# A change to a kernel

A Trainium2 kernel in raw Bass. Each change is traced through the code before it is run; then its result is given, and at the end why.

## The inputs

From the reference program:

~~~python
D_MODEL = 1024
BATCH = 1
SEQ = 512
DEPTH = 2
D_MLSTM = D_MODEL
N_MLSTM_HEADS = 4
MLSTM_HEAD_DIM = D_MLSTM // N_MLSTM_HEADS
D_CONV = D_MODEL
N_CONV_GROUPS = 8
D_MIX = D_MLSTM + D_CONV
D_IN_PROJ = 2 * D_MLSTM + 2 * D_CONV
MLSTM_CONV_K = 4
CONFORMER_CONV_K = 31
CHUNK = 128
D_FF = 4 * D_MODEL
N_ADA = 6
EPS = 1e-6
DEPTH_2 = 1
HEAD_DIM = 64
A_HEADS = 8
A_KV_HEADS = 2
IDX_HEADS = 8
IDX_DIM = 64
TOPK_MAX = 256
B_HEADS = 8
B_KV_HEADS = 2
WINDOW = 128
Q_BLOCK = 128
D_FF_2 = 4 * D_MODEL
ROPE_THETA = 10000.0
RMS_EPS = 1e-6
LN_EPS = 1e-6
A_Q = A_HEADS * HEAD_DIM
A_KV = A_KV_HEADS * HEAD_DIM
IDX_Q = IDX_HEADS * IDX_DIM
B_Q = B_HEADS * HEAD_DIM
B_KV = B_KV_HEADS * HEAD_DIM
SPLIT_SIZES = (A_Q, A_KV, A_KV, IDX_Q, IDX_DIM, IDX_HEADS, B_Q, B_KV, B_KV, D_MODEL, D_MODEL)
D_IN = sum(SPLIT_SIZES)
_drawn_inputs = setup_inputs
def setup_inputs(seed=0):
    out = dict(first_inputs(seed))
    for name, value in second_inputs(seed + 1).items():
        if name != "x":
            out[name + "_2"] = value
    return out
def setup_inputs(seed=0):
    import zlib
    import numpy as np
    out = dict(_drawn_inputs(seed))
    spreads = {}
    factors = {'b_conv_m': 4.332,
     'g_mh': 3.299,
     'b_dw': 3.629,
     'b_cn': 6.398,
     'attn_norm_w_2': 5.682,
     'idx_k_norm_w_2': 8.0,
     'idx_k_norm_b_2': 8.0,
     'sinks_2': 33.28,
     'mlp_norm_w_2': 3.331,
     'final_norm_w_2': 8.011}
    for name, (base, spread) in spreads.items():
        noise = np.random.default_rng([zlib.crc32(name.encode()), seed]).standard_normal(out[name].shape)
        drawn = base * np.exp(spread * noise) if base else spread * noise
        out[name] = __import__('jax').numpy.asarray(drawn.astype(out[name].dtype))
    for name, factor in factors.items():
        out[name] = (out[name] * factor).astype(out[name].dtype)
    return out
~~~

## The kernel

This version passes the check below. Parts that the changes do not touch are left out, as marked.

~~~python
from contextlib import ExitStack
import numpy as np
import concourse.bass as bass
from concourse import mybir
ALU = mybir.AluOpType
ACT = mybir.ActivationFunctionType
F32 = mybir.dt.float32
F32R = mybir.dt.float32r
P = 128
T = 512
D = 1024
NT = D // P
LAYERS = 2
HEADS = 4
BLK = T // P
FF = 4
# ... lines 17 to 27 left out
KC = 4
CW = 256
AHEAD = 3
EARLY = 6
I_GLU, I_XM, I_V, I_Q, I_K, I_GATE, I_Z, I_OUT, I_FF = 0, 16, 24, 26, 28, 30, 32, 40, 56
FF_CHUNKS = 16
LAYER_CHUNKS = I_FF + FF * FF_CHUNKS
GATE_CHUNKS = (I_GATE, I_GATE + 1)
# ... lines 36 to 42 stand in the diff
PARAM_DMAS = 15
class Signal:
    def __init__(self, sem, layer=0, group=0):
        self.sem, self.layer, self.group = sem, layer, group
class Place:
    def __init__(self, layer=0, group=None):
        self.layer, self.group = layer, group
    def value(self, signal, n):
        v = n
        if signal.layer:
            v = self.layer * signal.layer + v
        if signal.group and self.group is not None:
            v = self.group * signal.group + v
        return v
class Steps:
# ... lines 58 to 63 left out
    def wait(self, n=None):
        v = self.n if n is None else n
        for register, per in self.loops:
            v = register * per + v
        self.eng.wait_ge(self.sem, v)
# ... lines 69 to 76 left out
class Region:
    def __init__(self, tensors, starts):
        self.tensors, self.starts = tensors, starts
    def __getitem__(self, at):
        rows, columns = at
        k = max(k for k in range(len(self.tensors)) if self.starts[k] <= columns.start)
        start = self.starts[k]
        assert columns.stop <= self.starts[k + 1]
        return self.tensors[k][rows, columns.start - start:columns.stop - start]
# ... lines 86 to 89 left out
class Plan:
# ... lines 91 to 95 left out
    def chunk(self, tiles, finished=()):
        for at, n in finished:
            self.tile[n] = self.used[-1] + at + 1
# ... lines 99 to 130 left out
    plan = Plan(GATE_CHUNKS)
# ... lines 132 to 151 left out
LAYER = layer_plan()
# ... lines 153 to 155 left out
SELECTED = float(np.float32(-3e38))
# ... lines 157 to 184 left out
    plan = Plan(width={CHUNK_OF[2]: NT * IK})
# ... lines 186 to 202 left out
def program(nc, w, out):
    ctx = ExitStack()
    with ctx:
# ... lines 206 to 211 left out
        SLOT = NT * T
        HEAD_ROOM, ROWS_ROOM = 256, 248
        AROW, XROW = T + CONV_C - 1, T + CONV_M - 1
        SA, SB_, SC, SD = 0, SLOT, 2 * SLOT, 3 * SLOT
        SE = SD + NT * AROW
        SF = SE + NT * XROW + ROWS_ROOM
        SG, SH = SF + SLOT, SF + 2 * SLOT
# ... lines 219 to 226 left out
        def tile(slot, t, n=T):
# ... lines 228 to 230 left out
        with nc.sbuf_tensor("ring_f", [P, RING, KC, CW], F32) as ring_f:
# ... lines 232 to 245 left out
        mod = [sb(f"mod{l}", [P, 48]) for l in range(LAYERS)]
# ... lines 247 to 266 left out
        PB = [ps(f"product{i}") for i in range(4)]
# ... lines 268 to 340 left out
        first_loaded = [Signal(sem(f"first_ada_loaded{k}")) for k in range(ADA_GLU)]
# ... lines 342 to 346 left out
        ada_loaded = [Signal(sem(f"ada_loaded{b}"), 0, 16 * ADA_GROUP) for b in range(2)]
        ada_used = Signal(sem("ada_used"), 0, ADA_GROUP)
        ada_summed = Signal(sem("ada_summed"), 0, ADA_GROUP)
        ada_cols = Signal(sem("ada_columns"), 0, ADA_GROUP)
# ... lines 351 to 423 left out
        relu_ready = Signal(sem("relu_ready"), 8 * FF, 8)
        fh_ready = Signal(sem("hidden_high"), 8 * FF, 8)
        fs_ready = Signal(sem("hidden_split"), 8 * FF, 8)
# ... lines 427 to 473 left out
        def whole(slot, n):
            return slot.rearrange("p k c -> p (k c)")[:, 0:n]
        def params_bank(layer):
            return PM[3] if layer else PB[0]
# ... lines 478 to 489 left out
        def gained_square(b, t):
            return tile(SB_ if b else SC, t)
        def cross(b, k):
            return tile(SA if b else SD, k)
        def wait(eng, place, signal, n):
            eng.wait_ge(signal.sem, place.value(signal, n))
# ... lines 496 to 512 left out
        def _(sp):
# ... lines 514 to 516 left out
            def load(plan, i, src, dst=None):
                wait_used(sp, place, plan, i - RING)
                settled(sp)
                slot = ring_f[:, chunk_slot(i), :, :]
                sp.dma_start(slot if dst is None else dst(slot), src).then_inc(loaded[chunk_slot(i)].sem, 16)
            def load_pair(plan, i, matrix, row, col, between=None):
                for kh in range(2):
                    load(plan, i + kh, rows_of(matrix(row + kh * KC * P, col)))
                    if kh == 0 and between is not None:
                        between()
            def load_quad(plan, i, matrices, row, cols_, between=lambda n: None):
                for kh in range(2):
# ... lines 529 to 550 stand in the diff
                            load(plan, i0 + 8 + 4 * h + c, rows_of(second(g * D + 2 * P * c, h * T)),
                                 lambda slot: whole(slot, 2 * T).rearrange("p (k c) -> p k c", k=2))
                    return
                for p in range(4):
                    load_pair(plan, i0 + 8 + 2 * p, lambda r, c: second(r, c), g * D, p * CW,
                              (lambda: group_ada(2)) if p == 3 else None)
                    if p == 1:
                        group_ada(1)
            def load_first(unit):
                for b in range(2):
                    src = w["w_ada"][0, b * 4 * P:(b + 1) * 4 * P, unit_cols(unit)]
                    sp.dma_start(ada_raw(FIRST_RAW[unit], b), rows_of(src)).then_inc(first_loaded[unit].sem, 16)
            sp.dma_start(c_rows, w["c"][0].rearrange("(t p) -> t p", p=P)).then_inc(c_loaded.sem, 16)
            for s in range(BLK):
                sp.dma_start(x_rows[:, s, :], w["x"][0, s * P:(s + 1) * P, :]).then_inc(x_loaded.sem, 16)
            def load_params(l):
                vectors = [("b_ada", V_BADA), ("g_pre_mix", V_GPREM), ("g_post_mix", V_GPOSTM),
                           ("g_pre_mlp", V_GPREF), ("g_post_mlp", V_GPOSTF), ("b_conv_m", V_BCM),
                           ("g_mh", V_GMH), ("b_dw", V_BDW), ("g_cn", V_GCN), ("b_cn", V_BCN)]
                def param(dst, src):
                    sp.dma_start(dst, src).then_inc(params_loaded.sem, 16)
                for name, at in vectors:
                    src = w[name][l].rearrange("(t p) -> t p", p=P)
                    param(rows[l][at:at + src.shape[0], 0, :], src)
                param(rows[l][0:32, 1, :], w["w_conv_m"][l].rearrange("k (t p) -> (k t) p", p=P))
                for r, k0, k1, at in ((1, 0, 12, 32), (2, 12, 28, 0), (3, 28, CONV_C, 0)):
                    param(rows[l][at:at + (k1 - k0) * NT, r, :],
                          w["w_dw"][l, k0:k1].rearrange("k (t p) -> (k t) p", p=P))
                param(bgate, w["b_gates"][l].rearrange("(g a) -> g a", a=1))
            for l in range(LAYERS):
                place = Place(l)
                def w_in(r, c):
                    return w["w_in"][l, r:r + KC * P, c:c + CW]
                if l == 0:
                    wait(sp, place, consts, 1)
# ... lines 586 to 591 left out
                def whole_unit(k, freed_by=None):
                    if l == 0:
                        if freed_by is not None:
                            wait(sp, place, ada_summed, freed_by + 2)
# ... lines 596 to 598 left out
                if l == 0:
                    wait(sp, place, root_ready, 1)
                whole_unit(5)
                for p in range(1, 4):
                    load_pair(LAYER, I_GLU + 4 * p, w_in, 0, 3 * D + p * CW)
                    if p == 2:
                        whole_unit(7, 5)
                    load_pair(LAYER, I_GLU + 4 * p + 2, w_in, 0, 2 * D + p * CW)
                    if p == 1:
                        whole_unit(6, 4)
                for p in range(4):
                    load_pair(LAYER, I_XM + 2 * p, w_in, 0, p * CW)
                for i0, name in ((I_V, "w_v"), (I_Q, "w_q"), (I_K, "w_k")):
                    for c in range(2):
                        load(LAYER, i0 + c, w[name][l, 2 * c:2 * c + 2].rearrange("h (k p) e -> p (h k) e", p=P))
                for c, (r0, r1) in enumerate(((0, 2048), (2048, 3072))):
                    n = (r1 - r0) // T
                    load(LAYER, I_GATE + c,
                         w["w_gates"][l, r0:r1, :].rearrange("(a p h) g -> p a (h g)", p=P, h=HEADS),
                         lambda slot: gate_weights(slot, n))
                for p in range(4):
                    load_pair(LAYER, I_Z + 2 * p, w_in, 0, D + p * CW)
                def w_out(r, c):
                    return w["w_out"][l, r:r + KC * P, c:c + CW]
                for p in range(4):
                    load_pair(LAYER, I_OUT + 2 * p, w_out, D, p * CW)
                for p in range(4):
                    load_pair(LAYER, I_OUT + 8 + 2 * p, w_out, 0, p * CW)
                    if l == 0:
                        if p == 0:
# ... lines 629 to 641 stand in the diff
                def rows(r, c):
                    return w["w_in_2"][0, r:r + KC * P, c:c + n]
                return rows
            for r, name in enumerate(("attn_norm_w_2", "mlp_norm_w_2")):
                sp.dma_start(rows_2[r * NT:(r + 1) * NT, :],
                             w[name][0].rearrange("(t p) -> t p", p=P)).then_inc(params_2.sem, 16)
            sp.dma_start(idx_gain, w["idx_k_norm_w_2"][0].rearrange("(g a) -> g a", a=1)).then_inc(params_2.sem, 16)
            sp.dma_start(idx_move, w["idx_k_norm_b_2"][0].rearrange("(g a) -> g a", a=1)).then_inc(params_2.sem, 16)
            sp.dma_start(sink_row, w["sinks_2"]).then_inc(params_2.sem, 16)
            load_quad(SECOND, 0, w_in_2(CW), 0, (PROJ[0][0], PROJ[1][0]))
            for p, (col, n) in enumerate(PROJ):
                if p < 2:
                    pass
                elif n == CW:
                    load_pair(SECOND, CHUNK_OF[p], w_in_2(n), 0, col)
                else:
                    load(SECOND, CHUNK_OF[p], rows_of(w["w_in_2"][0, :, col:col + n]),
                         lambda slot: whole(slot, NT * n).rearrange("p (k c) -> p k c", k=NT))
                if p == 1:
                    for q in range(4):
                        sp.dma_start(C4[q * 32:(q + 1) * 32, :], w["rope_cos"][:, :]).then_inc(rope_loaded.sem, 16)
                        sp.dma_start(S4[q * 32:(q + 1) * 32, :], w["rope_sin"][:, :]).then_inc(rope_loaded.sem, 16)
            for c, (b, p) in enumerate(BRANCHES):
                src = w[("w_branch_a_2", "w_branch_b_2")[b]][0, :, p * CW:(p + 1) * CW]
                load(SECOND, J_BRANCH + c, rows_of(src))
            for p in range(4):
                load_pair(SECOND, J_OUT + 2 * p, lambda r, c: w["w_out_2"][0, r:r + KC * P, c:c + CW], 0, p * CW)
            sp.dma_start(final_gain, w["final_norm_w_2"].partition_broadcast(P)).then_inc(rope_loaded.sem, 16)
            with sp.Fori(0, FF) as g:
                place = Place(LAYERS, g)
                load_group(SECOND, J_FF,
                           lambda r, c: w["w_up_2"][0, r:r + KC * P, bass.ds(c, CW)],
                           lambda r, c: w["w_down_2"][0, bass.ds(r, 2 * P), c:c + T], g)
            for s in range(BLK):
                for e in range(2):
                    sp.wait_ge(out_ready[e].sem, s + 1)
                sp.dma_start(out[0, s * P:(s + 1) * P, :], out_rows[:, s, :]).then_inc(stored, 16)
            sp.wait_ge(stored, 16 * BLK)
        @block.gpsimd
        def _(pool):
# ... lines 682 to 698 left out
            pool.sem_inc(ada_used.sem, 1)
            pool.sem_inc(ada_summed.sem, 1)
            for b in range(4):
                pool.sem_inc(taken[b].sem, 1)
            def low_part(place, plan, i):
                if i in plan.plain:
                    return
                n = plan.width.get(i, KC * CW)
# ... lines 707 to 794 left out
        def _(act):
# ... lines 796 to 822 left out
            def output_stats(place, b, slot, gain, ready, weights):
                for t in range(NT):
# ... lines 825 to 827 left out
                    act.activation(out_square(b, t), tile(slot, t), ACT.Square).then_inc(y_sq.sem, 1)
                    if t < CHAINED:
                        act.activation(gained_square(b, t), tile(slot, t), ACT.Square, scale=gain(t)).then_inc(yg_sq.sem, 1)
# ... lines 831 to 851 left out
            def mlp_group(place, plan, ahead, i0, o0, stats=None, last=None):
                for t in range(NT):
                    ahead.of(place, i0 + t, last)
                    wait_done(act, place, plan, o0 + t)
                    if t >= 2:
                        wait_taken(act, place, o0 + t - 2)
                    act.activation(sqt[:, t % 2, :], bank(o0 + t)[:], ACT.Relu).then_inc(relu_ready.sem, 1)
                    if t:
                        hidden_high(place, o0, t - 1)
                hidden_high(place, o0, NT - 1)
                if stats is None:
                    ahead.of(place, i0 + FF_CHUNKS - 1 + EARLY - AHEAD, last)
                else:
                    def weights(t):
                        ahead.of(place, i0 + NT + t, last)
                    stats(lambda t: wait_taken(act, place, o0 + NT + t), weights)
            def hidden_high(place, o0, t):
                wait_taken(act, place, o0 + t)
# ... lines 870 to 873 left out
            class Taps:
                def __init__(self):
                    self.made = 0
                def first(self, place):
                    for t in range(TAP_TILE, TAP_TILE + SHARES):
                        wait_taken(act, place, o_glua(t))
                        act.activation(tile(SC, t), gated(t, 0, T), ACT.Identity, bias=cols[:, V_BDW + t:V_BDW + t + 1],
                                       scale=cols[:, V_WDW + t:V_WDW + t + 1]).then_inc(tap_first.sem, 1)
                def make(self, place, n):
                    for u in range(self.made, min(self.made + n, TAPS)):
# ... lines 884 to 886 left out
                        at = V_WDW + k * NT + t
                        act.activation(tap[u % 4], gated(t, k, T), ACT.Identity,
                                       scale=cols[:, at:at + 1]).then_inc(tap_ready.sem, 1)
# ... lines 890 to 900 left out
            def first_rows_out(k):
                wait(act, Place(), ada_used, k + 2)
                if k >= 2:
                    wait(act, Place(), ada_cols, k - 1)
                act.activation(first_rows[k % 2], PM[0 if k % 2 == 0 else 3][:], ACT.Copy).then_inc(ada_summed.sem, 1)
            for l in range(LAYERS):
# ... lines 907 to 942 left out
                wait(act, place, ada_summed, 1 + (ADA_GLU if l == 0 else 2 * ADA_UNITS))
                for t in range(NT):
# ... lines 945 to 951 left out
                    act.activation(tile_r(SG, t), bank(o)[:], ACT.Copy).then_inc(xmh_ready.sem, 1)
# ... lines 953 to 956 left out
                for hd in range(HEADS):
# ... lines 958 to 966 left out
                    for t in (2 * hd, 2 * hd + 1):
                        wait(act, place, xc_ready, t + 1)
                        act.activation(tile_r(SG, t), tile(SF, t), ACT.Copy).then_inc(xch_ready.sem, 1)
# ... lines 970 to 976 left out
                for hd in range(HEADS):
                    ahead.of(place, I_K + hd // 2)
                    wait_done(act, place, LAYER, O_K + 2 * hd + 1)
                    for t in (2 * hd, 2 * hd + 1):
                        o = O_K + t
                        act.activation(tile(SG, t), bank(o)[:], ACT.Copy).then_inc(taken[o % 4].sem, 1)
                    taps.make(place, 2)
                for j in range(8):
# ... lines 985 to 988 left out
                    for half, signal in ((0, vhalf_ready), (1, taken[o % 4])):
                        hd = 2 * (j % 2) + half
                        at = j // 2 * HEADS + hd
                        act.activation(vtok[:, j // 2, hd * 2 * P:(hd + 1) * 2 * P], bank(o)[:, half * 2 * P:(half + 1) * 2 * P],
                                       ACT.Copy, accum_out=v_sums[:, at:at + 1]).then_inc(signal.sem, 1)
# ... lines 994 to 1040 left out
                def head_squares(h):
                    for e in range(2):
                        t = 2 * h + e
                        wait_taken(act, place, o_head(h, e))
                        act.activation(head_square(t), tile(SG, t), ACT.Square).then_inc(sqn_ready.sem, 1)
# ... lines 1046 to 1255 left out
            def square_sums(k, s, part, signal):
                at = s % 2 * D // 2 if part.shape[1] < D else 0
# ... lines 1258 to 1280 left out
        def _(dve):
            steps = Steps(dve, dve_sem)
            pending = []
            def ada_take():
                while pending:
                    place, k, dst = pending.pop()
                    wait(dve, place, ada_cols, k + 1)
                    settled(dve)
                    steps.did(dve.tensor_copy(dst, PM[1][:, 0:4]))
            def ada_unit(place, k, dst, slot=SG):
                wait(dve, place, ada_summed, k + 1)
                for b in range(2):
                    if k < ADA_GLU:
                        wait(dve, place, first_loaded[k], 32)
                    else:
                        wait(dve, place, ada_loaded[b], 16 * (k + 1 - ADA_GLU))
                    for kk in range(4):
                        c_col = cact[:, 4 * b + kk:4 * b + kk + 1]
                        if b and kk == 3:
                            ada_take()
                        if b + kk:
                            if kk:
                                steps.wait()
                            else:
                                wait(dve, place, ada_used, k + 2)
                            ins = dve.scalar_tensor_tensor(ada_acc[:] if b and kk == 3 else PM[0][:], ada_raw(slot, b)[:, kk, :],
                                                           c_col, PM[0][:], ALU.mult, ALU.add)
                        else:
                            ins = dve.tensor_scalar(PM[0][:], ada_raw(slot, b)[:, kk, :], c_col, None, ALU.mult)
                        if kk < 3:
                            steps.did(ins)
                        elif b == 0:
                            ins.then_inc(ada_used.sem, 1)
                        else:
                            ins.then_inc(ada_summed.sem, 1)
                pending.append((place, k, dst))
# ... lines 1317 to 1364 left out
            def residual_beside(place, b, t):
                if t > CHAINED:
                    wait(dve, place, cross_ready, 3 * b + t - CHAINED + 1)
                elif t:
                    steps.wait()
                steps.did(dve.tensor_copy(PM[2][:], X[:, t, :]))
            def gain_columns(b, dst):
                steps.wait()
                g = scale[:, dst * NT + CHAINED:(dst + 1) * NT]
                steps.did(dve.tensor_tensor(one_gain[:, b, :, 1], g, g, ALU.mult))
            def boundary(place, b, slot, n, gain, gain_next, move):
                sums, beside = PM[3], PB[2]
                v, q, u = (beside[:, k * BLK:(k + 1) * BLK] for k in range(3))
# ... lines 1378 to 1380 left out
                def scaled(t):
                    steps.did(dve.tensor_tensor(passing(t), tile(slot, t), rb_out, ALU.mult))
# ... lines 1383 to 1389 left out
                def low(t):
                    wait(dve, following, hh_ready, 8 * n + t + 1)
                    if move is not None:
                        ins = dve.scalar_tensor_tensor(tile_r(SB_, t), passing(t), move(t), tile_r(SA, t).bitcast(F32),
                                                       ALU.add, ALU.subtract)
                    else:
                        ins = dve.tensor_tensor(tile_r(SB_, t), passing(t), tile_r(SA, t).bitcast(F32), ALU.subtract)
                    ins.then_inc(hs_ready.sem, 1)
                following = Place(place.layer + b)
# ... lines 1399 to 1431 left out
            def hidden(place, o0, k0):
                def low(t):
                    wait(dve, place, fh_ready, k0 + t + 1)
                    dve.tensor_tensor(tile_r(SD, t), va[:, t % 2, :], tile_r(SC, t).bitcast(F32),
                                      ALU.subtract).then_inc(fs_ready.sem, 1)
                for t in range(NT):
                    wait(dve, place, relu_ready, k0 + t + 1)
                    if t >= 2:
                        wait(dve, place, fs_ready, k0 + t - 1)
                    dve.scalar_tensor_tensor(va[:, t % 2, :], bank(o0 + t)[:], 0.0, sqt[:, t % 2, :],
                                             ALU.max, ALU.mult).then_inc(taken[(o0 + t) % 4].sem, 1)
# ... lines 1443 to 1450 stand in the diff
                    if between is not None and t % 2 == 0:
                        between(t // 2)
                    o = o0 + NT + t
                    if first is not None:
                        first(t)
                    wait_done(dve, place, plan, o)
                    dve.tensor_tensor(tile(SE, t), bank(o)[:], tile(SE, t), ALU.add).then_inc(taken[o % 4].sem, 1)
                    if final is not None:
                        wait_taken(dve, place, o)
                        final(t)
            def conv_pair(place, t0, taps, weight, src, dst, bias, signal, counted, begin=0, end=None, beside={}):
                end = taps if end is None else end
                steps.wait()
                for k in range(begin, end):
                    if k in beside:
                        beside[k]()
                    for t in (t0, t0 + 1):
                        wk = cols[:, weight + k * NT + t:weight + k * NT + t + 1]
                        running = PM[2 + t % 2][:]
                        sum_in = tile(dst, t) if k == begin else running
# ... lines 1471 to 1473 left out
                        else:
                            if k > begin:
# ... lines 1476 to 1483 left out
            def long_conv(place, t0, begin=0, end=CONV_C, beside={}):
                conv_pair(place, t0, CONV_C, V_WDW, gated, SC, lambda t: cols[:, V_BDW + t:V_BDW + t + 1], cv_ready,
                          conv_count(t0 + 1), begin, end, beside)
# ... lines 1487 to 1492 left out
            for at in (80, 120):
                steps.wait()
                steps.did(dve.tensor_tensor(gate_pick, gate_pick, ident[:, at:at + 8], ALU.add))
            steps.did(dve.tensor_tensor(row_pick[:], ident[:, 0:8], ident[:, 32:40], ALU.add))
            for at in (64, 96):
                steps.wait()
                steps.did(dve.tensor_tensor(row_pick[:], row_pick[:], ident[:, at:at + 8], ALU.add))
            dve.wait_ge(c_act.sem, 1)
            def take_params(place):
                wait(dve, place, cols_done, 1)
                steps.wait()
                src, cols = params_bank(place.layer), param_cols[place.layer]
# ... lines 1505 to 1514 left out
            for l in range(LAYERS):
                place = Place(l)
                md, cols = mod[l], param_cols[l]
                def pre_mixer(md, cols):
                    steps.wait()
                    steps.did(dve.tensor_tensor(md[:, 0:16], md[:, 0:16], cols[:, V_BADA:V_BADA + 16], ALU.add))
                    steps.wait()
                    steps.did(dve.scalar_tensor_tensor(scale[:, 0:NT], md[:, 8:16], 1.0, cols[:, V_GPREM:V_GPREM + NT],
                                                       ALU.add, ALU.mult))
                    steps.did(dve.tensor_copy(shift[:, 0:NT], md[:, 0:NT]))
                def add_bias(a, b):
                    steps.wait()
                    steps.did(dve.tensor_tensor(md[:, a:b], md[:, a:b], cols[:, V_BADA + a:V_BADA + b], ALU.add))
                    steps.wait()
                def gate_gain(dst, m, g):
                    steps.did(dve.tensor_tensor(scale[:, dst * NT:(dst + 1) * NT], md[:, m * NT:(m + 1) * NT],
                                                cols[:, g:g + NT], ALU.mult))
# ... lines 1532 to 1538 left out
                if l == 0:
# ... lines 1540 to 1547 left out
                    def last_gains():
                        wait(dve, place, ada_cols, ADA_FIRST)
# ... lines 1550 to 1557 left out
                def modulation(k, slot=SG):
                    if l == 0:
                        ada_unit(place, k, md[:, 4 * k:4 * k + 4], slot)
# ... lines 1561 to 1637 left out
                def centre_values():
# ... lines 1639 to 1643 left out
                    for s in range(BLK):
                        for hd in range(HEADS):
                            at = s * HEADS + hd
                            v = vtok[:, s, hd * 2 * P:(hd + 1) * 2 * P]
                            dve.tensor_scalar(v, v, v_sums[:, at:at + 1], None, ALU.add).then_inc(vc_ready.sem, 1)
# ... lines 1649 to 1676 left out
                def scaled(h):
# ... lines 1678 to 1680 left out
                    for e in range(2):
                        o = o_head(h, e)
                        dve.tensor_tensor(tile(SG, 2 * h + e), bank(o)[:], tap[h], ALU.mult).then_inc(taken[o % 4].sem, 1)
                def head_gate(h):
                    for t in (2 * h, 2 * h + 1):
                        wait(dve, place, sqn_ready, t + 1)
                        dve.scalar_tensor_tensor(tile(SG, t), tile(SG, t), cols[:, V_GMH + t:V_GMH + t + 1],
# ... lines 1688 to 1742 left out
                def head_low(t):
                    wait(dve, place, hyh_ready, t + 1)
                    dve.tensor_tensor(tile_r(SG, t), va[:, t % 2, :], tile_r(SF, t).bitcast(F32),
                                      ALU.subtract).then_inc(hys_ready.sem, 1)
                for t in range(NT):
                    if t >= 2:
                        wait(dve, place, hys_ready, t - 1)
                    dve.tensor_tensor(va[:, t % 2, :], tile(SG, t), PM[t // 2][:], ALU.mult).then_inc(hy_ready.sem, 1)
                    if t:
                        head_low(t - 1)
# ... lines 1753 to 1761 stand in the diff
                    if l == 0 and t == 4:
                        take_params(Place(1))
                    wait_taken(dve, place, o_outa(t))
                    wait_done(dve, place, LAYER, o)
# ... lines 1766 to 1776 stand in the diff
                    per_group = DVE_GROUP if l == 0 else 0
                    steps.enter(g, per_group)
# ... lines 1779 to 1785 stand in the diff
                    steps.leave(FF - 1)
                inner, g = Place(l, FF - 1), FF - 1
                def last_between(n):
                    if l == 0:
                        if n < ADA_GROUP:
                            at = g * (4 * ADA_GROUP) + 4 * n
                            ada_unit(inner, ADA_UNITS + n, mod[1][:, at:at + 4])
# ... lines 1793 to 1799 stand in the diff
                    steps.did(dve.tensor_copy(cols[:, 0:2 * NT], PM[0][:, 0:2 * NT]))
                    steps.did(dve.tensor_scalar(neg_sink, PM[0][:, 2 * NT:3 * NT], -1.0, None, ALU.mult))
                    steps.wait()
                    boundary(place, 1, SE, 0, lambda t: scale[:, 3 * NT + t:3 * NT + t + 1],
                             lambda t: cols[:, t:t + 1], None)
                else:
                    boundary(place, 1, SE, 0, lambda t: scale[:, 3 * NT + t:3 * NT + t + 1],
                             lambda t: scale[:, t:t + 1], lambda t: shift[:, t:t + 1])
# ... lines 1808 to 1891 left out
            def logits(u):
# ... lines 1893 to 1895 left out
                if wd < 4:
                    mask = mask_own if qb == 0 else mask_pair
                    first = neg_sink[:, h:h + 1]
                else:
                    mask = mask_own if qb == 0 else AM[qb][:, 0:n]
                    first = -SELECTED
# ... lines 1902 to 1904 left out
                if wd < 4:
                    dve.tensor_copy(LG[u % 4][:, n:n + 1], first).then_inc(sink_ready.sem, 1)
# ... lines 1907 to 1914 left out
            def sums_inverted(u):
                dve.wait_ge(exp_ready.sem, u + 2)
                at = u // 8 % 2 * 8 + u % 8
                dve.reciprocal(recip[:, u % 8:u % 8 + 2], stats[:, 16 + at:18 + at]).then_inc(recip_ready.sem, 1)
# ... lines 1919 to 1940 left out
            def window_gated(*tiles):
                for t in tiles:
# ... lines 1943 to 1945 left out
                    dve.tensor_tensor(tile(SG, t), bank(o)[:], tile(SG, t), ALU.mult).then_inc(taken[o % 4].sem, 1)
# ... lines 1947 to 1952 left out
            for t in range(NT + 1):
                if t < NT:
# ... lines 1955 to 1964 left out
                    dve.tensor_tensor(va[:, t % 2, :], va[:, t % 2, :], tile(SG, t), ALU.add).then_inc(mix_value.sem, 1)
# ... lines 1966 to 1994 left out
            with dve.Fori(0, FF - 1) as g:
                steps.enter(g, 0)
                inner = Place(LAYERS, g)
                hidden(inner, U_FF, 0)
                for n in range(2 * BLK):
                    add_rows(inner, n, lambda o, s: wait_done(dve, inner, SECOND, o))
                steps.leave(FF - 1)
            inner = Place(LAYERS, FF - 1)
            hidden(inner, U_FF, 0)
            for n in range(BLK):
                add_rows(inner, n, lambda o, s: wait_done(dve, inner, SECOND, o))
            dve.wait_ge(rope_loaded.sem, 16 * 9)
            for s in range(BLK):
                wait_taken(dve, inner, U_FF + NT + s)
# ... lines 2009 to 2012 left out
            for n in range(BLK, 2 * BLK):
                add_rows(inner, n, lambda o, s: dve.wait_ge(rows_done.sem, s + 1))
# ... lines 2015 to 2025 left out
        def _(pe):
# ... lines 2027 to 2051 left out
            def use_quad(place, plan, i, o, slots, need):
                for k in range(NT):
                    need(k)
                    for m in range(4):
                        c = i + 2 * (k // KC) + m // 2
                        s, kk, at = chunk_slot(c), k % KC, m % 2 * P
# ... lines 2058 to 2077 left out
            def spread(dst, columns):
                for s in range(BLK):
                    ins = pe.matmul(dst[:, s * P:(s + 1) * P], columns[:, s:s + 1].to_broadcast([P, P]), ident[:],
# ... lines 2081 to 2091 left out
            def narrow(dst, at, step, src, moving, start=False, stop=False):
                n = moving.shape[1]
                for s in range(BLK):
                    c = at + step * s
# ... lines 2096 to 2098 left out
            def chained_sums(place, b):
                wait(pe, place, y_sums, 2 * (CHAINED - 1) * (b + 1))
                narrow(PM[3], 0, 2, out_square(b, 0), ones[:, 0:1], start=True)
                narrow(PM[3], 1, 2, gained_square(b, 0), ones[:, 0:1])
                wait(pe, place, cross_ready, 3 * b + 1)
                narrow(PB[1], 0, 1, cross(b, 0), ones[:, 0:1], start=True)
# ... lines 2105 to 2126 left out
            def first_sums(k):
# ... lines 2128 to 2133 left out
                ins.then_inc(ada_used.sem, 1)
            def first_columns_out(k):
                wait(pe, Place(), ada_summed, k + 2)
                for c in range(4):
                    ins = pe.matmul(first_columns(k)[:, c:c + 1], first_rows[k % 2][:, c * P:(c + 1) * P], gate_pick[:, 0:1],
                                    start=True, stop=True)
                ins.then_inc(ada_cols.sem, 1)
            def ada_columns(place, k):
                wait(pe, place, ada_summed, k + 2)
# ... lines 2143 to 2153 stand in the diff
                    if between is not None:
                        between(p)
            pe.wait_ge(consts.sem, 1)
            pe.wait_ge(c_loaded.sem, 16)
            pe.transpose(PM[0][:, 0:NT], c_rows, ident[0:NT, 0:NT]).then_inc(c_cols.sem, 1)
            for t in range(NT):
                if t == 0:
                    pe.wait_ge(x_loaded.sem, 16 * BLK)
# ... lines 2162 to 2166 left out
            for l in range(LAYERS):
# ... lines 2168 to 2188 left out
                for p in range(4):
                    if p == 0:
                        use_quad(place, LAYER, I_GLU, O_GLU, (SA, SB_), h)
                    else:
                        use_pair(place, LAYER, I_GLU + 4 * p, o_glub(2 * p), (SA, SB_), h)
                        use_pair(place, LAYER, I_GLU + 4 * p + 2, o_glua(2 * p), (SA, SB_), h)
                    if l == 0:
                        ada_columns(place, ADA_FIRST + p)
                for p in range(4):
                    use_pair(place, LAYER, I_XM + 2 * p, O_XM + 2 * p, (SA, SB_), h)
# ... lines 2199 to 2202 left out
                for i0, o0, ready, slots in ((I_V, O_V, xm_split, (SG, SH)), (I_Q, O_Q, xc_split, (SG, SF)),
                                             (I_K, O_K, xc_split, (SG, SF))):
                    x = Need(ready)
                    for c in range(2):
                        use_chunk(place, LAYER, i0 + c,
                                  [(o0 + 2 * hd + e, [(2 * (hd - 2 * c) + kt, e * P, slots, 2 * hd + kt)
# ... lines 2209 to 2220 left out
                for i, kinds in ((I_GATE, (0, 1)), (I_GATE + 1, (2,))):
                    wait_loaded(pe, place, i)
                    weights = gate_weights(ring_f[:, chunk_slot(i), :, :], 2 * len(kinds))
                    for a, kind in enumerate(kinds):
                        o0 = (O_Q, O_K, O_V)[kind]
                        for dt in range(2):
                            for hd in range(HEADS):
                                t = 2 * hd + dt
                                wait_taken(pe, place, o0 + t)
# ... lines 2230 to 2269 left out
                for s in range(BLK):
                    for n, row in enumerate((a_row, m_row)):
                        at = (n * BLK + s) * HEADS
# ... lines 2273 to 2395 left out
                wait(pe, place, den_ready, HEADS)
                for s in range(BLK):
                    for hd in range(HEADS):
                        ins = quarter_spread(PM[hd][:, s * P:(s + 1) * P], hd, s)
                        if s == BLK - 1:
                            ins.then_inc(hrn_ready.sem, 1)
                conv_product(6)
                conv_product(7)
# ... lines 2404 to 2427 stand in the diff
                    pe.matmul(PM[0][:, 2 * NT:3 * NT], ones[0:1, :], sink_row, start=True, stop=True).then_inc(cols_2.sem, 1)
                boundary(place, 1)
            place = Place(LAYERS)
            need = Need(lambda k: wait(pe, place, hs_ready, k + 1))
            def values(k):
                o = (U_AV, U_BV)[k]
                wait_taken(pe, place, o)
                if k:
# ... lines 2436 to 2453 left out
            for p, (col, n) in enumerate(PROJ[:P_GATE]):
                o = FIRST_OF[p]
                if p == 0:
                    use_quad(place, SECOND, 0, o, (SA, SB_), need)
                elif p == 1:
                    pass
                elif n == CW and p < P_SCORES:
                    use_pair(place, SECOND, CHUNK_OF[p], o, (SA, SB_), need)
                elif n == CW:
                    for kh in range(2):
                        turn = 4 * (p - P_SCORES) + 2 * kh
                        use_half(place, SECOND, CHUNK_OF[p], o, (SA, SB_), kh, need, lambda: score_pair(turn))
                        score_pair(turn + 1)
                else:
# ... lines 2468 to 2471 left out
                    for k in range(NT):
                        need(k)
                        ins = product(bank(o)[0:n, :], high[:, k * n:(k + 1) * n], low[:, k * n:(k + 1) * n],
                                      tile_r(SA, k), tile_r(SB_, k), k == 0, k == NT - 1)
# ... lines 2476 to 2489 left out
            def qk(u):
# ... lines 2491 to 2494 left out
                k0 = 0 if a else max(qb - 1, 0) * P
                pe.matmul(PM[u % 2][:, 0:n], q, (AKD if a else BKD)(kv)[b:b + HD, k0:k0 + n],
# ... lines 2497 to 2514 left out
            def pv_pair(u):
# ... lines 2516 to 2522 left out
                k0 = 0 if a else max(qb - 1, 0)
# ... lines 2524 to 2531 left out
            def side_job(n, parts=range(KC)):
                if n < GATE_JOBS:
                    wd, kh, m = n // 4, n // 2 % 2, n % 2
                    o, i = u_gate(2 * wd + m), CHUNK_OF[P_GATE + wd] + kh
                    first, last, need_of = kh == 0, kh == 1, lambda kk: None
                    operands = [(tile_r(SA, KC * kh + kk), tile_r(SB_, KC * kh + kk)) for kk in range(KC)]
                else:
# ... lines 2539 to 2541 left out
                    first, last, need_of = True, True, lambda kk: None if b else split_a(kk)
# ... lines 2543 to 2636 left out
~~~

## The check

Each version is built for the chip and then run in the instruction-level simulator with its race detector on. The run must end, and the outputs must be finite and agree with the reference within bounds. A version can fail by a data race, a semaphore race, a deadlock, NaN or inf, wrong values, a read of memory that it has not written, or a refusal by the build. The simulator fills memory that was never written with NaN and refuses most reads of bytes that still belong to an earlier tile.

## Change 1, to the kernel above

~~~diff
--- before.py
+++ after.py
@@ -36,7 +36,8 @@
 O_GLU, O_XM, O_V, O_Q, O_K, O_VT, O_Z, O_HEAD, O_OUTH, O_FF = 0, 16, 24, 32, 40, 48, 56, 64, 80, 88
 FF_TILES = 16
 LAYER_TILES = O_FF + FF * FF_TILES
-ADA_FIRST, ADA_GLU, ADA_UNITS, ADA_GROUP = 4, 8, 12, 3
+ADA_FIRST, ADA_GLU, ADA_LATE, ADA_UNITS, ADA_GROUP = 4, 8, 10, 12, 3
+K_LATE = ADA_LATE + (FF - 1) * ADA_GROUP
 FIRST_UNITS = (0, 2, 1, 3)
 V_BADA, V_GPREM, V_GPOSTM, V_GPREF, V_GPOSTF, V_BCM, V_GMH, V_BDW, V_GCN, V_BCN = 0, 48, 56, 64, 72, 80, 88, 96, 104, 112
 V_WCM, V_WDW = 128, 160
@@ -529,22 +530,27 @@
                     for n in range(2):
                         load(plan, i + 2 * kh + n, rows_of(matrices(row + kh * KC * P, cols_[n])))
                         between(2 * kh + n)
-            def load_ada(layer, columns, k, slot=SG, halves=(0, 1)):
+            def load_ada(layer, columns, k, slot=SG, halves=(0, 1), at=None):
                 for b in halves:
-                    wait(sp, place, (ada_used, ada_summed)[b], k + 1)
+                    wait(sp, at or place, (ada_used, ada_summed)[b], k + 1)
                     settled(sp)
                     src = w["w_ada"][layer, b * 4 * P:(b + 1) * 4 * P, columns]
                     sp.dma_start(ada_raw(slot, b), rows_of(src)).then_inc(ada_loaded[b].sem, 16)
             def unit_cols(unit):
                 return slice(unit * T, (unit + 1) * T)
-            def load_group(plan, i0, first, second, g, k_ada=None):
+            def load_group(plan, i0, first, second, g, k_ada=None, beside=None):
                 def group_ada(n):
                     if k_ada is not None:
                         load_ada(1, bass.ds(g * (ADA_GROUP * T) + n * T, T), k_ada + n)
                 load_quad(plan, i0, lambda r, c: first(r, c), 0, (g * D, g * D + CW))
-                group_ada(0)
+                if beside is None:
+                    group_ada(0)
+                else:
+                    beside()
                 for p in range(2, 4):
                     load_pair(plan, i0 + 2 * p, lambda r, c: first(r, c), 0, g * D + p * CW)
+                if beside is not None:
+                    group_ada(0)
                 if plan is SECOND:
                     for h in range(2):
                         for c in range(NT // 2):
@@ -629,13 +635,22 @@
                             wait(sp, place, head_done, 3 * HEADS)
                         if p == 1:
                             load_params(1)
-                        load_ada(l, unit_cols(ADA_GLU + p), ADA_GLU + p, SB_)
-                with sp.Fori(0, FF) as g:
+                        if p < ADA_LATE - ADA_GLU:
+                            load_ada(l, unit_cols(ADA_GLU + p), ADA_GLU + p, SB_)
+                def first(r, c):
+                    return w["w_ff1"][l, r:r + KC * P, bass.ds(c, CW)]
+                def second(r, c):
+                    return w["w_ff2"][l, bass.ds(r, KC * P), c:c + CW]
+                def late_units():
+                    if l == 0:
+                        for n in range(ADA_UNITS - ADA_LATE):
+                            wait_place, k = Place(l), K_LATE + n
+                            load_ada(0, unit_cols(ADA_LATE + n), k, SG, at=wait_place)
+                with sp.Fori(0, FF - 1) as g:
                     place = Place(l, g)
-                    load_group(LAYER, I_FF,
-                               lambda r, c: w["w_ff1"][l, r:r + KC * P, bass.ds(c, CW)],
-                               lambda r, c: w["w_ff2"][l, bass.ds(r, KC * P), c:c + CW],
-                               g, ADA_UNITS if l == 0 else None)
+                    load_group(LAYER, I_FF, first, second, g, ADA_LATE if l == 0 else None)
+                place = Place(l, FF - 1)
+                load_group(LAYER, I_FF, first, second, FF - 1, ADA_UNITS if l == 0 else None, late_units)
                 place = Place(l)
             place = Place(LAYERS)
             def w_in_2(n):
@@ -1443,8 +1458,12 @@
                     if t:
                         low(t - 1)
                 low(NT - 1)
-            def mlp_group(place, plan, o0, k0, between=None, first=None, final=None):
+            def mlp_group(place, plan, o0, k0, between=None, first=None, final=None, begin=None, ready=None):
+                if begin is not None:
+                    begin()
                 hidden(place, o0, k0)
+                if ready is not None:
+                    ready()
                 wait(dve, Place(place.layer), y_cleared, 1)
                 settled(dve)
                 for t in range(NT):
@@ -1753,9 +1772,10 @@
                 head_low(NT - 1)
                 for t in range(NT):
                     o = O_OUTH + t
-                    if t % 2 == 0:
-                        modulation(ADA_GLU + t // 2, SB_)
-                    if l == 0 and t == 5:
+                    if t % BLK == 0:
+                        modulation(ADA_GLU + t // BLK, SB_)
+                    if l == 0 and t == NT - 1:
+                        ada_take()
                         add_bias(32, 40)
                         pre_hidden()
                     residual_beside(place, 0, t)
@@ -1766,11 +1786,6 @@
                     dve.tensor_tensor(tile(SA, t), bank(o)[:], tile(SA, t), ALU.add).then_inc(taken[o % 4].sem, 1)
                     wait_taken(dve, place, o)
                     residual_product(place, 0, SA, lambda u: scale[:, NT + u:NT + u + 1], t)
-                ada_take()
-                if l == 0:
-                    add_bias(40, 48)
-                    gate_gain(3, 5, V_GPOSTF)
-                    gain_columns(1, 3)
                 boundary(place, 0, SA, 1, lambda t: scale[:, NT + t:NT + t + 1],
                          lambda t: scale[:, 2 * NT + t:2 * NT + t + 1], lambda t: shift[:, NT + t:NT + t + 1])
                 with dve.Fori(0, FF - 1) as g:
@@ -1779,7 +1794,7 @@
                     inner = Place(l, g)
                     def between(n):
                         if n < ADA_GROUP:
-                            ada_unit(inner, ADA_UNITS + n, mod[1][:, bass.ds(g * (4 * ADA_GROUP) + 4 * n, 4)])
+                            ada_unit(inner, ADA_LATE + n, mod[1][:, bass.ds(g * (4 * ADA_GROUP) + 4 * n, 4)])
                         else:
                             ada_take()
                     mlp_group(inner, LAYER, O_FF, 0, between if l == 0 else None)
@@ -1793,7 +1808,19 @@
                         else:
                             ada_take()
                             pre_mixer(mod[1], param_cols[1])
-                mlp_group(inner, LAYER, O_FF, 0, last_between, first=lambda t: residual_beside(place, 1, t),
+                def late_units():
+                    if l == 0:
+                        for n in range(ADA_UNITS - ADA_LATE):
+                            at = 4 * (ADA_LATE + n)
+                            ada_unit(place, K_LATE + n, md[:, at:at + 4])
+                def late_gains():
+                    if l == 0:
+                        ada_take()
+                        add_bias(40, 48)
+                        gate_gain(3, 5, V_GPOSTF)
+                        gain_columns(1, 3)
+                        steps.wait()
+                mlp_group(inner, LAYER, O_FF, 0, last_between, begin=late_units, ready=late_gains, first=lambda t: residual_beside(place, 1, t),
                           final=lambda t: residual_product(place, 1, SE, lambda u: scale[:, 3 * NT + u:3 * NT + u + 1], t))
                 if l == LAYERS - 1:
                     dve.wait_ge(cols_2.sem, 1)
@@ -2143,11 +2170,13 @@
                 for c in range(4):
                     ins = pe.matmul(PM[1][:, c:c + 1], ada_acc[:, c * P:(c + 1) * P], ones[:, 0:1], start=True, stop=True)
                 ins.then_inc(ada_cols.sem, 1)
-            def mlp_group(place, plan, i0, o0, k0, between=None, amid=None):
+            def mlp_group(place, plan, i0, o0, k0, between=None, amid=None, late=None):
                 h = Need(lambda k: wait(pe, place, hs_ready, 8 + k + 1))
                 use_quad(place, plan, i0, o0, (SA, SB_), h)
                 for p in range(2, 4):
                     use_pair(place, plan, i0 + 2 * p, o0 + 2 * p, (SA, SB_), h)
+                    if late is not None:
+                        late(p - 2)
                 f = Need(lambda k: wait(pe, place, fs_ready, k0 + k + 1))
                 for p in range(4):
                     use_pair(place, plan, i0 + 8 + 2 * p, o0 + NT + 2 * p, (SC, SD), f, amid if p == 3 else None)
@@ -2404,24 +2433,23 @@
                 y = Need(lambda k: wait(pe, place, hys_ready, k + 1))
                 for p in range(4):
                     use_half(place, LAYER, I_OUT + 8 + 2 * p, O_OUTH + 2 * p, (SF, SG), 0, y)
-                    if l == 0 and p:
-                        ada_columns(place, ADA_GLU + p - 1)
+                    if l == 0 and p % 2:
+                        ada_columns(place, ADA_GLU + p // 2)
                     use_half(place, LAYER, I_OUT + 8 + 2 * p, O_OUTH + 2 * p, (SF, SG), 1, y,
                              (lambda: chained_sums(place, 0)) if p == 3 else None)
                     if l == 0 and p == 1:
                         params_columns(Place(1), 1)
-                if l == 0:
-                    ada_columns(place, ADA_GLU + 3)
                 boundary(place, 0)
-                def between_in(inner):
+                def between_in(inner, k0=ADA_LATE):
                     def between(p):
                         if p < ADA_GROUP:
-                            ada_columns(inner, ADA_UNITS + p)
+                            ada_columns(inner, k0 + p)
                     return between if l == 0 else None
                 with pe.Fori(0, FF - 1) as g:
                     mlp_group(Place(l, g), LAYER, I_FF, O_FF, 0, between_in(Place(l, g)))
                 inner = Place(l, FF - 1)
-                mlp_group(inner, LAYER, I_FF, O_FF, 0, between_in(inner), lambda: chained_sums(place, 1))
+                mlp_group(inner, LAYER, I_FF, O_FF, 0, between_in(inner, ADA_UNITS), lambda: chained_sums(place, 1),
+                          (lambda n: ada_columns(place, K_LATE + n)) if l == 0 else None)
                 if l == LAYERS - 1:
                     pe.wait_ge(params_2.sem, 16 * 5)
                     pe.transpose(PM[0][:, 0:2 * NT], rows_2, ident[0:2 * NT, 0:2 * NT])
~~~

### Trace

1. Hunks in order.
   - Constants: `ADA_LATE = 10`, `K_LATE = 10 + 3*3 = 19`.
   - SP `load_ada` gains `at`. `load_group` gains `beside`, placed after the quad, with `group_ada(0)` then moved after the pairs.
   - SP layer: units 8 and 9 alone go to SB_. The FF loop runs 3 trips and the last group is peeled, with `late_units` loading units 10 and 11 of layer 0 into SG as k = 19, 20.
   - DVE `mlp_group` gains `begin` (before `hidden`) and `ready` (after it).
   - DVE head-output loop: modulation at t = 0 and 4, and `ada_take` with `pre_hidden` at t = 7.
   - DVE: the gains for columns 40:48 are removed before the boundary and moved to `late_gains`.
   - DVE `between` starts from ADA_LATE. `late_units` does units 19 and 20 as `begin`.
   - PE `mlp_group` gains `late`, called after each of the pairs p = 2, 3. Head-output columns move to p = 1 and 3. `between_in` gets `k0`.

2. Does the numbering of k stay gapless? Units 0 to 9 come first. The loop gives 10+3g+n, so 10..18 for g = 0..2. The late units are 19 and 20. The last group is 12+9+n = 21..23. That is 24 units, matching the `2 * ADA_UNITS` used in the next layer's wait `1 + 2*ADA_UNITS`.

3. Do the `ada_loaded` values follow? Unit 8 waits 16 and unit 9 waits 32. Loop g = 0, n = 0 waits 16*3 = 48, and g = 1 waits 48+48 = 96, after 6 loads. Late unit 19 in `Place(l)` waits 16*12 = 192: 2+9+1 = 12 loads. Unit 21 in `Place(l, 3)` waits 16*5+144 = 224: the 14th load. All agree. `at=wait_place` has no group, so `ada_used` and `ada_summed` wait 20 and 21 there, which is consistent with the initial increments by the pool.

4. Which columns are written? Late units write `md[:, 40:44]` and `md[:, 44:48]`. The last group writes `mod[1]` at 36, 40 and 44, and the loop 0..35. Nothing overlaps. With g a Python 3, `bass.ds(3*1536 + n*512, 512)` is an ordinary slice.

5. Head-output loop. DVE t = 0 sums unit 8 (`ada_summed` = 10). PE at p = 1, after its first half, runs `ada_columns(place, 8)`, which waits 10. DVE at t = 4 sums unit 9, and its internal `ada_take` wants `ada_cols` 9, given at p = 1. PE's pair p = 1 fills tiles 2 and 3, so it needs nothing from DVE's t = 4. At p = 3, `ada_columns(place, 9)` waits `ada_summed` 11, given at t = 4. Tiles 6 and 7 there reuse the banks of tiles 2 and 3, already drained. DVE t = 7 takes `ada_cols` 10. No cycle. `pre_hidden` needs columns 32:40, which are units 8 and 9, both taken by then.

6. Could unit 10, the first that `load_ada` puts into SG, overwrite SG while PE still reads `(SF, SG)` for p = 3? It now waits `ada_used` 11 (unit 9, at t = 4) instead of 13 (unit 11, at t = 6). Neither value covers p = 3's reads. What does is the ring wait on the quad before it, `wait_used(sp, place, plan, i - RING)` for chunk 59. RING and that helper are left out, so this place stays open and carries no verdict.

7. Now the last group, l = 0, on DVE. The pending list is empty on entry: loop trip g = 2 ends with `between(3)`, which calls `ada_take()`. Then `begin()` runs `late_units` before `hidden(place, o0, k0)`.
   - `ada_unit(place, 19, ...)` waits `ada_summed` 20 and its loads, does its eight steps and raises `ada_summed` to 21. `ada_take` inside it finds nothing. It appends (place, 19, dst).
   - `ada_unit(place, 20, ...)` runs its first half. At b = 1, kk = 3, the line `if b and kk == 3: ada_take()` pops unit 19 and emits `wait(dve, place, ada_cols, k + 1)`, a wait for 20.
   
   So DVE stops at `ada_cols >= 20` before any instruction of `hidden`.

8. Who raises `ada_cols` to 20? No initial increment is printed for it, and `first_columns_out` and `ada_columns` each add one per unit, so 20 needs the columns of unit 19. PE gives those in `late(p - 2)` at p = 2, which stands after `use_pair(place, plan, i0 + 2 * p, o0 + 2 * p, ...)`. PE's order is therefore: quad into tiles 88..91, the pair for tiles 92 and 93, then `ada_columns(place, 19)`.

9. Can the pair for tiles 92 and 93 run while DVE is stopped? There are four product banks, `PB = [ps(f"product{i}") for i in range(4)]`, and `taken[o % 4]` counts their release. Tiles 88..91 fill banks 0..3. Tile 92 is 92 % 4 = 0, the bank that holds tile 88. Its release is in DVE's `hidden`: `dve.scalar_tensor_tensor(va[:, t % 2, :], bank(o0 + t)[:], ...).then_inc(taken[(o0 + t) % 4].sem, 1)`. ACT's relu also reads the bank but raises only `relu_ready`. The body of `use_pair` is left out. PE must still await that release before overwriting bank 0, as the printed `wait_taken(pe, place, o0 + t)` in the gate part shows for the same scheme, and without it tile 88 would be lost.

10. Could something else break the cycle? `hidden` comes after `begin()` in DVE program order, and the Trainium skill calls the VectorE queue strict FIFO, so a later instruction cannot pass the blocked wait. PE's instructions are issued in order too; its queue pulls only weight loads ahead, and MATMULs keep program order. SP has loaded unit 20: its halves need `ada_used` 21 and `ada_summed` 21, both given by unit 19. So the raw data is there and does not help. ACT waits for DVE at `wait_taken(act, place, o0 + t)`. No other engine touches `ada_cols`.

    The cycle is: DVE waits `ada_cols` 20 from PE; PE waits the release of tile 88 from DVE.

11. The other late piece: `ready` calls `late_gains`, whose `ada_take` takes unit 20, with `late(1)` after pair p = 3. By then `hidden` has drained every bank, so that place alone would close. It is never reached.

12. Weighing: counts, slots and column ranges agree throughout. The SG load of step 6 is undecided on hidden lines. The circular wait in the last feed-forward group of layer 0 holds on every schedule, because taking unit 19 is buried in unit 20's sum before `hidden`. The forecast is that the run stops there, with PE and DVE waiting on each other.

Verdict before the run: it deadlocks (chance of passing: 4 in 100).

### Result

The version deadlocked.

~~~text
DeadlockException: Deadlock detected!
simulate(): machine quiescent with 51 timeline(s) still parked — deadlock:
  core 0 I-11972: parked on SemWait { wait: SyncWait { sync_type: semaphore, id: 108, ant_name: Some("product_taken0"), wait_mode: sem_ge_imm, wait_value: Some(36), wait_reg: None }, receive_overhead_ns: 29 }
  core 0 
~~~

## Trying a fix

Steps 7 to 9 found it. The cut message's `product_taken0` at 36 is tile 136's release: 1 initial plus 35 bank-0 tiles, 0 to 136. Tile 136 is tile 88 in group 3. A repair must give unit 19's columns before PE needs that release.

~~~diff
--- before.py
+++ after.py
@@ -2175,7 +2175,7 @@
                 use_quad(place, plan, i0, o0, (SA, SB_), h)
                 for p in range(2, 4):
-                    use_pair(place, plan, i0 + 2 * p, o0 + 2 * p, (SA, SB_), h)
                     if late is not None:
                         late(p - 2)
+                    use_pair(place, plan, i0 + 2 * p, o0 + 2 * p, (SA, SB_), h)
                 f = Need(lambda k: wait(pe, place, fs_ready, k0 + k + 1))
                 for p in range(4):
~~~

Unit 19's columns now follow the quad, whose banks group 2 released. They need only `ada_summed` 21, raised without PE, so DVE can take them, finish unit 20 and enter `hidden`. Unit 20's columns then wait for 22, already independent of the pairs. SP holds the pair loads until unit 19 is summed, which needs none of them. The remaining risk is the SG load of step 6 and gains moved past `hidden`; both look ordered. Chance of passing: 83 in 100.

The patched version passed the check.

The pass confirms that the circular wait is gone and that the feared second fault did not show; the patched version was not run on a chip. It cures the fault. It gives up issuing each late pair ahead of that unit's columns. The first try says "A repair must give unit 19's columns before PE needs that release"; taking unit 19 after `hidden` has freed the banks would also break the cycle. No other printed place needs mending.

## Why change 1 failed

The rule comes from the code: two in-order engines must not each place the wait that the other satisfies ahead of their own signal. Before the change, `hidden` came first in DVE's group and `ada_take` ran only after it, so the banks of the group's first eight tiles were freed before any wait for columns in that group. The Trainium skill calls the VectorE queue strict FIFO and keeps MATMULs in program order, so a chip would hang too (not run).

The trace in hindsight. The forecast was right, for the right cause. Steps 7 to 9 decided it.

Step 10 is false in "No other engine touches `ada_cols`": ACT waits on it in `first_rows_out` (`wait(act, Place(), ada_cols, k - 1)`). That wait increments nothing, so the cycle stands.

Step 9 inferred the bank wait of `use_pair` from left-out lines. The line that it quotes from the gate part does not show such a wait: it waits for the release of every q, k and v tile, two or more to a bank, and not for the one tile whose bank is filled next. The patched version, which only moves `late` ahead of `use_pair`, supports it. The parked wait on `product_taken0` fits it too, but may be ACT's in `hidden_high`, which waits for the same release.

Step 6's doubt about SG rested on left-out lines. The patched version keeps that load unchanged and passed, which settles it for the simulator only.

To carry over. When work is placed ahead of the loop that frees product banks, check that each wait inside it, including one buried in a helper such as `ada_take`, is met by PE before PE needs one of those banks again.
